# A change to a kernel

A Trainium2 kernel in raw Bass. Each change is traced through the code before it is run; then its result is given, and at the end why.

## The inputs

From the reference program:

~~~python
D_MODEL = 1024
BATCH = 1
SEQ = 256
DEPTH = 1
N_META = 16
D_MIX = 2 * D_MODEL
SSD_HEAD_DIM = 64
SSD_HEADS = 24
D_SSD = SSD_HEADS * SSD_HEAD_DIM
SSD_GROUPS = 4
SSD_STATE = 128
SSD_CONV = 4
SSD_CHUNK = 128
D_XBC = D_SSD + 2 * SSD_GROUPS * SSD_STATE
D_SC = D_MIX - D_SSD
SC_CONV = 3
D_IN = D_SSD + D_XBC + SSD_HEADS + 3 * D_SC
PEER_HEADS = 8
PEER_KEYS = 128
PEER_EXPERTS = PEER_KEYS * PEER_KEYS
PEER_TOPK = 16
PEER_QDIM = 256
PEER_HALF = PEER_QDIM // 2
PEER_BLOCK = 512
EPS = 1e-6
DEPTH_2 = 2
N_A_LAYERS = DEPTH_2 // 2
N_B_LAYERS = DEPTH_2 - N_A_LAYERS
HG_EXPAND = 128
HG_HEADS = D_MODEL // HG_EXPAND
HG_DV = D_MODEL // HG_HEADS
HG_CHUNK = 32
ATT_HEAD_DIM = 64
ATT_Q_HEADS = D_MODEL // ATT_HEAD_DIM
ATT_KV_HEADS = 2
ATT_GROUP = ATT_Q_HEADS // ATT_KV_HEADS
WINDOW = 128
D_FF = 2816
CONV_WIDTH = 3
F32 = jnp.float32
_drawn_inputs = setup_inputs
def setup_inputs(seed=0):
    out = dict(first_inputs(seed))
    for name, value in second_inputs(seed + 1).items():
        if name != "x":
            out[name + "_2"] = value
    return out
def setup_inputs(seed=0):
    import zlib
    import numpy as np
    out = dict(_drawn_inputs(seed))
    spreads = {}
    factors = {'hg_norm_2': 3.036,
     'hg_lb_logits_2': 7.027,
     'hg_out_norm_2': 5.064,
     'kv_norm_2': 8.0,
     'attn_norm_2': 8.0,
     'attn_sinks_2': 83.793,
     'ffn_norm_2': 2.838,
     'ffn_conv_b_2': 4.368,
     'final_norm_2': 22.842}
    for name, (base, spread) in spreads.items():
        noise = np.random.default_rng([zlib.crc32(name.encode()), seed]).standard_normal(out[name].shape)
        drawn = base * np.exp(spread * noise) if base else spread * noise
        out[name] = __import__('jax').numpy.asarray(drawn.astype(out[name].dtype))
    for name, factor in factors.items():
        out[name] = (out[name] * factor).astype(out[name].dtype)
    return out
~~~

## The kernel

This version passes the check below. Parts that the changes do not touch are left out, as marked.

~~~python
from contextlib import ExitStack
import numpy as np
import concourse.bass as bass
from concourse import mybir
F32 = mybir.dt.float32
F32R = mybir.dt.float32r
U32 = mybir.dt.uint32
BF16 = mybir.dt.bfloat16
ACT = mybir.ActivationFunctionType
ALU = mybir.AluOpType
AX = mybir.AxisListType
P = 128
D = 1024
KT = D // P
SEQ = 256
TT = SEQ // P
META = 16
TM = META + SEQ
# ... lines 19 to 26 left out
PH, TOPK = 8, 16
KEYS = 128
KEPT = 4
# ... lines 30 to 41 left out
N_V = N_U + KEYS
N_HG = N_V + KEYS
# ... lines 44 to 49 left out
RING = 4
# ... lines 51 to 60 left out
NVEC = sum(w for _, w in VEC.values())
# ... lines 62 to 64 left out
class Chain:
# ... lines 66 to 72 left out
    def link(self, ins):
        self.inc(ins)
        self.wait()
def steps(eng, count, unroll, body, chain=None, per=0):
# ... lines 77 to 95 left out
def build(nc, t):
    ctx = ExitStack()
    with ctx:
# ... lines 99 to 103 left out
        whi = sb("whi", RING * 1024, F32R)
        wlo = sb("wlo", RING * 1024, F32R)
        x2 = sb("x2", 2 * KT * TM, F32R)
        xhi, xlo = x2[:, 0:KT * TM], x2[:, KT * TM:2 * KT * TM]
# ... lines 108 to 110 left out
        vec = sb("vec", NVEC)
        ident = sb("ident", P)
# ... lines 113 to 115 left out
        bank = [ctx.enter_context(nc.psum_tensor(f"bank{i}", [P, 512], F32)) for i in range(8)]
# ... lines 117 to 130 left out
        hi_ready = sem("hi_ready")
        lo_ready = sem("lo_ready")
        slabs_done = sem("slabs_done")
        bank_done = sem("bank_done")
        up_evac = sem("up_evac")
        conv_begun = sem("conv_begun")
        silu_done = sem("silu_done")
        y_new = sem("y_new")
# ... lines 139 to 143 left out
        vec_in = sem("vec_in")
        act_self, dve_self = (sem(n) for n in ("act_self", "dve_self"))
        ss_done, ms_done, rt_done, rs_done = (sem(n) for n in ("ss_done", "ms_done", "rt_done", "rs_done"))
        nt_done, tr_done, nhi_done, nlo_done = (sem(n) for n in ("nt_done", "tr_done", "nhi_done", "nlo_done"))
        h_done = sem("h_done")
        out_done = sem("out_done")
        S = {}
        def s(name):
            if name not in S:
                S[name] = sem(name)
            return S[name]
# ... lines 155 to 167 left out
        def load(sp, n0, i, r, U, back=0):
# ... lines 169 to 196 left out
        def up(pe, n0, u0, i, r, U, T, t0=0, Tall=SEQ, uU=None, between=None, x_ready=None, x_free=None, banks=2,
               at_bank=None):
            n, u = at(n0, i, r, U), at(u0, i, r, U if uU is None else uU)
            q, b = slot(n0, r), (u0 + r) % banks if at_bank is None else at_bank
            pe.wait_ge(lo_ready, n + 1)
            if at_bank is not None:
                pass
            elif u0 + r >= banks:
                pe.wait_ge(up_evac, u + 3 - banks)
            elif banks == 2:
                pe.wait_ge(up_evac, u + 1)
            for k in range(KT):
                w = slice(q * 1024 + k * P, q * 1024 + (k + 1) * P)
                x = slice(k * Tall + t0, k * Tall + t0 + T)
                if x_ready is not None:
                    pe.wait_ge(nlo_done, x_ready + k + 1)
                nc.tensor.matmul(bank[b][:, 0:T], whi[:, w], xhi[:, x], start=k == 0, stop=False)
                nc.tensor.matmul(bank[b][:, 0:T], whi[:, w], xlo[:, x], start=False, stop=False)
                last = nc.tensor.matmul(bank[b][:, 0:T], wlo[:, w], xhi[:, x], start=False,
                                        stop=k == KT - 1)
                if x_free is not None and k < KT - 1:
                    last.then_inc(x_free, 1)
                if between and k == KT // 2 - 1:
                    between()
            last.then_inc(slabs_done, 1)
        def up_halves(pe, n0, u0, i, r, U, uU=None, x_ready=None, between=None):
            n, u = at(n0, i, r, U), at(u0, i, r, U if uU is None else uU)
            q, b = slot(n0, r), (u0 + r) % 2
            pe.wait_ge(hi_ready, n + 1)
            pe.wait_ge(up_evac, u + 1)
# ... lines 227 to 234 left out
            if x_ready is not None:
                pe.wait_ge(lo_ready, n + 1)
                for k in range(KT):
                    pe.wait_ge(nlo_done, x_ready + k + 1)
# ... lines 239 to 241 left out
                    if k < KT - 1:
                        short(k, False)
            else:
                for k in range(KT):
                    long(k)
                if between:
                    between()
                pe.wait_ge(lo_ready, n + 1)
# ... lines 250 to 256 stand in the diff
                x = slice(k * SEQ + tt * P, k * SEQ + (tt + 1) * P)
# ... lines 258 to 263 stand in the diff
                    nc.tensor.matmul(o, xhi[:, x], wlo[:, w], start=False, stop=False)
                    last = nc.tensor.matmul(o, xlo[:, x], whi[:, w], start=False, stop=k == KT - 1)
            last.then_inc(slabs_done, 1)
        def down_half(o, y, nh, q, first):
            w = slice(q * 1024 + nh * 512, q * 1024 + (nh + 1) * 512)
            nc.tensor.matmul(o, yhi[:, y], whi[:, w], start=first, stop=False, skip_group_check=True)
            nc.tensor.matmul(o, yhi[:, y], wlo[:, w], start=False, stop=False, skip_group_check=True)
            return nc.tensor.matmul(o, ylo[:, y], whi[:, w], start=False, stop=True, skip_group_check=True)
        def down(pe, n0, d0, i, r, U, dU=None, dr=None, first=False):
# ... lines 273 to 275 left out
            pe.wait_ge(lo_ready, n + 1)
# ... lines 277 to 281 left out
            last.then_inc(slabs_done, 1)
# ... lines 283 to 297 left out
        def down_ready(pe, z, n, d):
            pe.wait_ge(lo_ready, n + z + 1)
            pe.wait_ge(y_lo, d + z + 1)
        def end_bank(n, d, p):
            down_bank(1, n, d, p).then_inc(bank_done if p < 3 else slabs_done, 1)
        def down_last(pe, n, d, a):
# ... lines 304 to 306 left out
            if a in (T_ATT, T_OUT):
                down_bank(0, n, d, 2)
                down_bank(0, n, d, 3).then_inc(slabs_done, 1)
# ... lines 310 to 321 left out
        U_U = U_WQ + 16
        U_HG = U_U + KEYS
# ... lines 324 to 333 left out
        H_OLD, G_FINAL = arena[:, 10 * D:12 * D], arena[:, 12 * D:13 * D]
        meta_x = arena[:, 0:D]
# ... lines 336 to 338 left out
        def first_norm_sums(act):
# ... lines 340 to 343 left out
            act.wait_ge(s("meta_in"), 16)
# ... lines 345 to 348 left out
        def first_norm_scale(dve):
# ... lines 350 to 356 left out
            nc.vector.reciprocal(RS, RT).then_inc(rs_done, 1)
            dve.wait_ge(rs_done, 1)
            dve.wait_ge(s("meta_in"), 16)
# ... lines 360 to 365 left out
        def first_norm_tokens(act):
            act.wait_ge(rs_done, 1)
            act.wait_ge(s("h_in1"), 16)
            for half in range(2):
                c = slice(D + half * 512, D + (half + 1) * 512)
                nc.scalar.activation(nt[:, c], h[:, c], ACT.Copy, scale=RS[:, 1:2]).then_inc(s("nt_mid"), 1)
        def first_norm_pe(pe):
            pe.wait_ge(vec_in, 32)
            for j in range(KT):
# ... lines 375 to 378 left out
                nc.tensor.transpose(o[:, 0:P], nt[:, 2 * D + j * P:2 * D + (j + 1) * P], ident[:, :])
                for tt in range(TT):
                    last = nc.tensor.transpose(o[:, META + tt * P:META + (tt + 1) * P],
                                               nt[:, tt * D + j * P:tt * D + (j + 1) * P], ident[:, :])
                last.then_inc(tr_done, 1)
        def first_norm_hi(act):
            for j in range(KT):
# ... lines 386 to 393 stand in the diff
                                               in1=xhi[:, x].bitcast(F32), op0=ALU.mult,
                                               op1=ALU.subtract).then_inc(nlo_done, 1)
# ... lines 396 to 400 left out
        HG_COL, HG_GAIN = tiny[:, 0:KT], tiny[:, KT:2 * KT]
# ... lines 402 to 406 left out
        def add(dve, a, p):
            if p < 3:
                dve.wait_ge(bank_done, 3 * a + p + 1)
            else:
                dve.wait_ge(slabs_done, D_END[a] + RING)
# ... lines 412 to 425 left out
        def root_turned(dve, a, tt):
            dve.wait_ge(turn_rt, R_BASE[a] + tt + 1)
            nc.vector.reciprocal(TRS[:, tt:tt + 1], TRT[:, tt:tt + 1]).then_inc(turn_rs, 1)
# ... lines 429 to 591 left out
        def turn_lo(dve, a, gain, again=0):
            for j in range(KT):
# ... lines 594 to 596 left out
                nc.vector.scalar_tensor_tensor(out=xlo[:, x], in0=turned(j), scalar=gain_of(gain, j),
                                               in1=xhi[:, x].bitcast(F32), op0=ALU.mult,
                                               op1=ALU.subtract).then_inc(nlo_done, 1)
        def y_act(act, n0, d0, i, r, U, src, prev):
            d = at(d0, i, r, U)
            yq = (d0 + r) % 2
            act.wait_ge(slabs_done, at(n0, i, r, U) - prev + 1 + RING)
            nc.scalar.activation(yhi[:, yq * SEQ:(yq + 1) * SEQ], src, ACT.Copy).then_inc(y_hi, 1)
# ... lines 605 to 645 left out
        CHUNK = (slice(0, META), slice(META, META + P), slice(META + P, TM))
        CW = (META, P, P)
# ... lines 648 to 659 stand in the diff
            pe.wait_ge(h_in, 16)
# ... lines 661 to 669 stand in the diff
                up(pe, n, n, 0, 0, 4, TM - C_FROM, C_FROM, TM, banks=IN_BANKS)
        def sc_slab(m):
            return N_SC + m + (XS_T if m >= SC_FIRST else 0)
        SC_FROM = (META - 2, META - 2, META)
        def sc_pe(pe, m):
            up(pe, sc_slab(m), sc_slab(m), 0, 0, 4, TM - SC_FROM[m % 3], SC_FROM[m % 3], TM)
# ... lines 676 to 678 left out
        def z_act(act, j):
            act.wait_ge(slabs_done, N_Z + j + 1 + RING)
            if j == 0:
                act.wait_ge(up_evac, N_Z + 2)
            b = Z_SPARE.get(j, (N_Z + j) % 2)
            nc.scalar.activation(ZS[:, j * SEQ:(j + 1) * SEQ], bank[b][:, 0:SEQ], ACT.Silu)\
                .then_inc(up_evac, 1)
        def sc_act(act, m):
            n, j = sc_slab(m), m // 3
            split_hi(act, n + AHEAD, 0, 0, 4)
            if m % 3 == 0:
                act.wait_ge(slabs_done, n + 1 + RING)
                act.wait_ge(up_evac, n + 2)
                if j:
                    act.wait_ge(s("sc_prod"), j)
                nc.scalar.activation(SCC[:, 0:SEQ + 2], bank[n % 2][:, 0:SEQ + 2], ACT.Copy).then_inc(up_evac, 1)
        def sc_dve(dve, chain, m):
            n, j = sc_slab(m), m // 3
            split_lo(dve, n + AHEAD, 0, 0, 4)
            if m % 3 == 1:
                dve.wait_ge(slabs_done, n + 1 + RING)
                dve.wait_ge(up_evac, n + 2)
                chain.link(nc.vector.tensor_tensor(PR[:, 0:SEQ + 2], bank[n % 2][:, 0:SEQ + 2], SCC[:, 0:SEQ + 2], ALU.mult))
                nc.vector.tensor_scalar(CV[:, 0:SEQ], PR[:, 2:SEQ + 2], V("sc_w", 3 * j + 2), None, ALU.mult)\
                    .then_inc(up_evac, 1)
                dve.wait_ge(up_evac, n + 1 + 2)
# ... lines 705 to 710 left out
            if m % 3 == 2:
                dve.wait_ge(s("sc_prod"), j + 1)
                dve.wait_ge(slabs_done, n + 1 + RING)
                nc.vector.tensor_tensor(Y[:, j * SEQ:(j + 1) * SEQ], CV[:, 0:SEQ],
                                        bank[n % 2][:, 0:SEQ], ALU.mult).then_inc(up_evac, 1)
        def first_column(n):
            return C_FROM if isinstance(n, int) and n > XBC_T - 4 else 0
        def act_in_proj(act, chain):
# ... lines 719 to 722 left out
            act.wait_ge(vec_in, 32)
# ... lines 724 to 727 left out
            def first(n0, i, r):
                n = at(n0, i, r, 4)
                act.wait_ge(slabs_done, n + 1 + RING)
# ... lines 731 to 735 left out
            def silu(n0, i, r):
                n = at(n0, i, r, 4)
                act.wait_ge(up_evac, n + 1 + 2)
                b, c0 = (n0 + r) % 2, META if first_column(n) else 0
                dst = xbc(n - 1)[:, c0:TM] if isinstance(n, int) else XBC[:, bass.ds((n - 1) * TM, TM)]
                nc.scalar.activation(dst, CV[:, b * TM + c0:(b + 1) * TM], ACT.Silu).then_inc(silu_done, 1)
# ... lines 742 to 751 left out
                silu(n, 0, 0)
            silu(XBC_T, 0, 0)
# ... lines 754 to 761 stand in the diff
            for r in range(3):
                nc.vector.tensor_copy(SEL3[32 * r:32 * r + 32, :],
                                      ident[32 * r:32 * r + 32, 32 * r:32 * r + HEADS]).then_inc(s("sel"), 1)
            nc.vector.tensor_copy(SELR[0:HEADS, :].rearrange("p (r h) -> p r h", r=3),
                                  ident[0:HEADS, 0:32].unsqueeze(1).to_broadcast([HEADS, 3, 32])).then_inc(s("sel"), 1)
            dve.wait_ge(slabs_done, 1 + RING)
            nc.vector.tensor_scalar(DTR[0:HEADS, :], bank[0][0:HEADS, 0:TM], V("dt_bias")[0:HEADS, :], None,
                                    ALU.add).then_inc(up_evac, 1)
            def conv(i, r, n0=1):
# ... lines 771 to 774 left out
                for sh in (1, 2, 3):
                    at_out = c0 + 4 if c0 else sh
                    ins = nc.vector.scalar_tensor_tensor(
# ... lines 778 to 783 left out
                ins.then_inc(up_evac, 1)
# ... lines 785 to 792 left out
        def dve_ssd(dve, chain):
# ... lines 794 to 808 left out
            dve.sem_inc(s("acs"), 1)
            dve.wait_ge(s("dst"), 3)
            nc.vector.tensor_scalar(LDG[a, :], ident[a, 0:HEADS], EL[a, :], None, ALU.mult).then_inc(s("acs"), 1)
# ... lines 812 to 853 left out
                if g == 1:
                    split_lo(dve, N_Z + 10 + AHEAD, 0, 0, 4)
# ... lines 856 to 862 stand in the diff
                        out=YS[:, k * SEQ + (c - 1) * P:k * SEQ + c * P],
                        in0=xbc(k)[:, CHUNK[c]], scalar=V("d_skip", k),
                        in1=bank[5 + m % 2][:, x * P:(x + 1) * P],
                        op0=ALU.mult, op1=ALU.add).then_inc(s("y_out"), 1)
            for k in range(4 * GROUPS):
                m, hh = k // 2, k % 2
# ... lines 869 to 875 stand in the diff
                q = slice((k % 2) * 384, (k % 2 + 1) * 384)
                dve.wait_ge(s("ll"), k + 1)
                if k >= 2:
                    dve.wait_ge(s("y_half"), k - 1)
                nc.vector.tensor_tensor(
                    MM[:, q].rearrange("p (x l) -> p x l", l=P), LL[:, q].rearrange("p (x l) -> p x l", l=P),
                    CBM[:, (m % 2) * P:(m % 2 + 1) * P].unsqueeze(1).to_broadcast([P, 3, P]), ALU.mult)\
                    .then_inc(s("mm"), 1)
                if k - 1 in K_SC:
                    sc_dve(dve, chain, K_SC[k - 1])
                if hh and m:
# ... lines 887 to 890 left out
        def act_ssd(act, chain):
# ... lines 892 to 908 left out
            nc.scalar.activation(ELB, bank[7][:, 0:HEADS], ACT.Copy).then_inc(s("elb"), 1)
            for j in range(1, XS_T):
                split_hi(act, N_Z + j + AHEAD, 0, 0, 4)
                z_act(act, j)
                if j == 2:
                    for c in (0, 1):
# ... lines 915 to 917 left out
                        nc.scalar.activation(BTOK[0:CW[c], c * 512:(c + 1) * 512], bank[6 + c][0:CW[c], :],
                                             ACT.Copy).then_inc(s("btok"), 1)
# ... lines 920 to 924 left out
            def decays(k):
# ... lines 926 to 932 left out
                c, g, hh = 1 + k // 8, (k // 2) % 4, k % 2
# ... lines 934 to 966 left out
        def pe_ssd(pe):
# ... lines 968 to 1018 left out
            def half_r(k):
                c, g, hh = 1 + k // 8, (k // 2) % 4, k % 2
# ... lines 1021 to 1042 left out
            for k in range(4 * GROUPS):
                m, hh = k // 2, k % 2
# ... lines 1045 to 1055 left out
                for x in range(3):
                    hd = g * GH + hh * 3 + x
# ... lines 1058 to 1061 left out
                    state = S0 if c == 1 else S1
                    nc.tensor.matmul(o, XDT[:, c * DSSD + hd * HP:c * DSSD + (hd + 1) * HP], MM[:, q],
                                     start=True, stop=False)
# ... lines 1065 to 1073 stand in the diff
            for g in range(GROUPS):
                pe.wait_ge(s("sq_sum"), 2 * (g // 2) + 2)
# ... lines 1076 to 1079 left out
        def group_spread(pe):
            pe.wait_ge(s("g_rs"), 1)
            for b in range(2 * GROUPS):
                last = nc.tensor.matmul(bank[2 + b // 4][:, (b % 4) * P:(b % 4 + 1) * P],
# ... lines 1084 to 1090 stand in the diff
            pool.wait_ge(s("tri"), 32)
            nc.gpsimd.memset(BTOK[:, 0:GROUPS * NST], 0.0).then_inc(s("meta_rows"), 1)
# ... lines 1093 to 1105 left out
            nc.gpsimd.tensor_tensor(S1.rearrange("p (h d) -> p h d", d=HP), S0.rearrange("p (h d) -> p h d", d=HP),
                                    ELB.unsqueeze(2).to_broadcast([P, HEADS, HP]), ALU.mult)\
                .then_inc(s("s0e"), 1)
            for k in range(4 * GROUPS):
                c, g = 1 + k // 8, (k // 2) % 4
                q = slice((k % 2) * 384, (k % 2 + 1) * 384)
                pool.wait_ge(s("ee"), k + 1)
                if k >= 2:
                    pool.wait_ge(s("y_half"), k - 1)
                nc.gpsimd.tensor_tensor(
                    CE[:, q].rearrange("p (x l) -> p x l", l=P), EE[:, q].rearrange("p (x l) -> p x l", l=P),
                    xbc(XS_T + GROUPS + g)[:, CHUNK[c]].unsqueeze(1).to_broadcast([P, 3, P]), ALU.mult)\
                    .then_inc(s("ce"), 1)
                if k % 2 == 0 and k >= 4:
# ... lines 1120 to 1185 left out
        def dve_wout(dve):
            def normed(k):
                y = YS[:, k * SEQ:(k + 1) * SEQ]
                g = k // GT
                nc.vector.scalar_tensor_tensor(out=y, in0=y, scalar=V("ssd_norm", k),
                                               in1=bank[2 + g // 2][:, (g % 2) * SEQ:(g % 2 + 1) * SEQ],
                                               op0=ALU.mult, op1=ALU.mult).then_inc(s("y_normed"), 1)
# ... lines 1193 to 1245 left out
        def plan():
            wide = [(1.65, "half", tt, hs) if hs < 2 * PH else (2.7, "pairs", tt, hs - 2 * PH)
# ... lines 1248 to 1400 left out
        def dve_peer(dve, chain):
# ... lines 1402 to 1537 left out
            def prod(k0, i, r):
                k = at(k0, i, r, 4)
                q, b = (k0 + r) % 4, (D_V + k0 + r) % 2
                if isinstance(k, int) and k < KEPT:
                    dve.wait_ge(up_evac, U_U + KEYS - KEPT + k + 1 + 2)
# ... lines 1543 to 1547 left out
                nc.vector.tensor_tensor(PRD[:, b * SEQ:(b + 1) * SEQ], HR[:, q * SEQ:(q + 1) * SEQ], gk, ALU.mult)\
                    .then_inc(y_new, 1)
# ... lines 1550 to 1572 left out
        def pool_peer(pool):
# ... lines 1574 to 1576 left out
            for a in range(TOPK):
                nc.gpsimd.memset(SIXTEEN[:, a * NHK:(a + 1) * NHK], float(a)).then_inc(s("sixteen"), 1)
# ... lines 1579 to 1587 stand in the diff
            spill_at = N_WQ + 8
            straight = N_Z + XS_T
            for n in range(RING, straight):
                load(sp, n, 0, 0, 4)
            steps(sp, spill_at - straight, 4, lambda i, r: load(sp, straight, i, r, 4))
            sp.wait_ge(turn_nt, NT_BASE[T_WQ + 1])
            sp.wait_ge(turn_nb, 1)
            sp.dma_start(t["h_spill"], h[:, :]).then_inc(s("h_spilled"), 16)
            lead = RING + AHEAD
            steps(sp, N_U + lead - spill_at, 4, lambda i, r: load(sp, spill_at, i, r, 4))
            for q in range(4):
                sp.sem_inc(spill_sem(q), 16)
# ... lines 1600 to 1603 left out
            def put(i, r):
                sp.wait_ge(up_evac, at(U_U, i, r, 4) + 1 + 2)
                sp.dma_start(act_dram(i, r), HR[:, r * SEQ:(r + 1) * SEQ]).then_inc(spill_sem(r), 16)
# ... lines 1607 to 1614 left out
            def fetch(k0, i, r):
                q = (k0 + r + 3) % 4
                sp.wait_ge(y_new, at(k0, i, r, 4))
                sp.dma_start(HR[:, q * SEQ:(q + 1) * SEQ], act_dram(i, r, k0 - 1)).then_inc(spill_sem(q), 16)
# ... lines 1619 to 1646 left out
        QK = [c(HG_H * SEQ), c(HG_H * SEQ)]
# ... lines 1648 to 1650 left out
        ONR = c(P)
# ... lines 1652 to 1654 left out
        OSS, OMS, ORT, ORS = (c(16) for _ in range(4))
        ONC = c(1)
        CKN = c(HG_H * SEQ)
        OO, OSQ = QK[0], QK[1]
# ... lines 1659 to 1667 left out
        HG_BANKS = 4
        def pe_hgrn(pe):
            turn_pe_late(pe, T_HG)
# ... lines 1671 to 1676 stand in the diff
                up_wide(pe, N_HG + 16 + k // 8 * 8, k % 8, s("v_out") if k == 8 else None)
            def level(x):
# ... lines 1679 to 1682 left out
                def bank_free(b):
                    if before is not None:
# ... lines 1685 to 1694 left out
                for hc in range(2 * HG_H):
                    if hc % 4 == 0:
                        bank_free(hc // 4)
                    q = slice(hc * P, (hc + 1) * P)
# ... lines 1699 to 1708 stand in the diff
            for x in LEVEL_ORDER:
                level(x)
                for k in AFTER[x]:
                    wide(k)
# ... lines 1713 to 1725 left out
            def wide_last(nh):
                for z in range(2):
                    n = N_HG + 16 + 14 + z
                    q = slot(n, 0)
                    if nh == 0:
                        pe.wait_ge(lo_ready, n + 1)
                    w = slice(q * 1024 + nh * 512, q * 1024 + (nh + 1) * 512)
                    for tt in range(TT):
# ... lines 1734 to 1738 left out
                        if nh and tt:
                            last.then_inc(slabs_done, 1)
# ... lines 1741 to 1764 left out
        def halves(ap, half):
            return ap.rearrange("p (t a h) -> p a t h", t=TT, a=2)[:, half]
        def act_hgrn(act, chain):
            act.wait_ge(s("hg_gain"), 1)
            turn_act_late(act, T_HG, HG_GAIN)
            split_hi(act, N_HG - 1 + AHEAD, 0, 0, 4)
# ... lines 1771 to 1773 left out
            split_hi(act, N_HG + AHEAD, 0, 0, 4)
            square_u(act, 2)
# ... lines 1776 to 1781 stand in the diff
                    split_hi(act, N_HG + 2 + j + AHEAD, 0, 0, 4)
                act.wait_ge(up_evac, U_HG + j + 1 + 2)
                f = slice(j * SEQ, (j + 1) * SEQ)
                nc.scalar.activation(FG[:, f], FG[:, f], ACT.Sigmoid).then_inc(s("f_sig"), 1)
            for j in range(8):
                split_hi(act, N_HG + 8 + j + AHEAD, 0, 0, 4)
# ... lines 1788 to 1792 left out
                if j == 4:
                    act.wait_ge(up_evac, U_HG + 12 + 2)
                if j >= 4:
                    act.wait_ge(slabs_done, N_HG + 8 + j + 1 + RING)
                    nc.scalar.activation(QQ[:, j * SEQ:(j + 1) * SEQ], bank[(U_HG + j) % HG_BANKS][:, 0:SEQ], ACT.Copy)\
                        .then_inc(up_evac, 1)
# ... lines 1799 to 1818 left out
            def roots(half):
                act.wait_ge(s("o_ms"), half + 1)
                nc.scalar.activation(halves(ORT, half), halves(OMS, half), ACT.Sqrt).then_inc(s("o_rt"), 1)
            def gates(half):
                for tt in range(TT):
                    b = 2 * tt + half
                    if half and tt:
                        act.wait_ge(slabs_done, N_HG + 32 + RING)
# ... lines 1827 to 1830 left out
            def y(j):
                act.wait_ge(s("o_tr"), 2 * (j // 4) + j % 2 + 1)
                act.wait_ge(slabs_done, N_HGO + j - 2 + 1 + RING)
                yq = (D_HGO + j) % 2
                nc.scalar.activation(yhi[:, yq * SEQ:(yq + 1) * SEQ], turned_y(j), ACT.Copy, scale=ONC)\
                    .then_inc(y_hi, 1)
            def slot_free(k):
                if k == 8:
                    act.wait_ge(slabs_done, N_HG + 16 + 8 + RING)
# ... lines 1840 to 1866 left out
        def bound_logits(dve, chain):
            l0, l1 = V("lb_logits", 0, 8), V("lb_logits", 8, 8)
            chain.link(nc.vector.tensor_tensor(LBM, l0, l1, ALU.max))
            nc.vector.tensor_tensor(LBE[:, 0:8], l0, LBM, ALU.subtract).then_inc(s("lb_x"), 1)
            nc.vector.tensor_tensor(LBE[:, 8:16], l1, LBM, ALU.subtract).then_inc(s("lb_x"), 1)
        def lower_bounds(dve, chain):
            dve.wait_ge(s("lb_e"), 1)
            chain.link(nc.vector.tensor_tensor(LBS, LBE[:, 0:8], LBE[:, 8:16], ALU.add))
            chain.link(nc.vector.reciprocal(LBS, LBS))
# ... lines 1876 to 1882 stand in the diff
            split_lo(dve, N_HG - 1 + AHEAD, 0, 0, 4)
            split_lo(dve, N_HG + AHEAD, 0, 0, 4)
            lower_bounds(dve, chain)
            factor_dve(dve, T_HG)
            def taken(j, out):
                if j == 0:
                    dve.wait_ge(s("row_ready"), 1)
                dve.wait_ge(slabs_done, N_HG + j + 1 + RING)
                nc.vector.tensor_tensor(out, bank[(U_HG + j) % HG_BANKS][:, 0:SEQ], ROW, ALU.mult)\
                    .then_inc(up_evac, 1)
# ... lines 1893 to 1908 left out
            def differences(x):
                m = span_of(x)
                if x >= 2:
                    dve.wait_ge(s("level_mm"), 16 * (PLACE_OF[x - 2] + 1))
                e = QK[x % 2].rearrange("p (b w) -> p b w", w=2 * m)
                c3 = CUM.rearrange("p (b w) -> p b w", w=2 * m)
                k3 = CKN.rearrange("p (b w) -> p b w", w=2 * m)
                ref = c3[:, :, m - 1:m].to_broadcast([P, HG_H * SEQ // (2 * m), m])
                nc.vector.tensor_tensor(e[:, :, m:2 * m], c3[:, :, m:2 * m], ref, ALU.subtract)\
                    .then_inc(s("dcum"), 1)
# ... lines 1919 to 1932 stand in the diff
                    dve.wait_ge(s("logf"), 1)
                    for hd in range(HG_H):
# ... lines 1935 to 1942 stand in the diff
                m = span_of(x)
                dve.wait_ge(s("e_q"), x + 1)
# ... lines 1945 to 1964 left out
            dve.wait_ge(up_evac, U_HG + 16 + 2)
            dve.wait_ge(s("q_silu"), 3)
            dve.wait_ge(s("scores_zero"), 1)
            dve.wait_ge(s("hg_in"), 48)
# ... lines 1969 to 1981 left out
            def sums(half):
# ... lines 1983 to 1987 left out
                                            AX.X, ALU.add).then_inc(s("o_ss"), 1)
                dve.wait_ge(s("o_ss"), 2 * half + 2)
                nc.vector.tensor_scalar(halves(OMS, half), halves(OSS, half), 1.0 / P, EPS, ALU.mult, ALU.add)\
                    .then_inc(s("o_ms"), 1)
            def normed(half):
                dve.wait_ge(s("o_rt"), half + 1)
                chain.link(nc.vector.reciprocal(halves(ORS, half), halves(ORT, half)))
                for tt in range(TT):
                    b = 2 * tt + half
                    q = slice(b * 512, (b + 1) * 512)
                    nc.vector.tensor_tensor(
                        OO[:, q].rearrange("p (h d) -> p h d", d=P),
                        bank[4 + b][:, :].rearrange("p (h d) -> p h d", d=P),
                        ORS[:, 4 * b:4 * b + 4].unsqueeze(2).to_broadcast([P, 4, P]), ALU.mult)\
                        .then_inc(s("o_norm"), 1)
            def gated(half):
                for tt in range(TT):
                    b = 2 * tt + half
                    q = slice(b * 512, (b + 1) * 512)
                    dve.wait_ge(s("o_norm"), 2 * half + tt + 1)
                    dve.wait_ge(s("g_out"), 2 * half + tt + 1)
                    nc.vector.tensor_tensor(OO[:, q], OO[:, q], GS[:, q], ALU.mult).then_inc(s("o_gated"), 1)
            def y(j):
                dve.wait_ge(y_hi, D_HGO + j + 1)
                yq = (D_HGO + j) % 2
                nc.vector.scalar_tensor_tensor(out=ylo[:, yq * SEQ:(yq + 1) * SEQ], in0=turned_y(j), scalar=ONC,
                                               in1=yhi[:, yq * SEQ:(yq + 1) * SEQ].bitcast(F32), op0=ALU.mult,
                                               op1=ALU.subtract).then_inc(y_lo, 1)
# ... lines 2016 to 2025 stand in the diff
                split_lo(dve, N_HGO + j + AHEAD, 0, 0, 4)
        def pool_hgrn(pool):
            split_lo_pool(pool, N_V + KEYS - 2 + AHEAD)
            pool.wait_ge(y_new, KEYS)
            pool.dma_start(GROW, t["final_norm"]).then_inc(s("hg_in"), 16)
            pool.dma_start(MASK, t["tables"][:, TAB_LEVEL:TAB_LEVEL + len(LEVELS) * P]).then_inc(s("hg_in"), 16)
            pool.dma_start(ONR, t["hg_out_norm"]).then_inc(s("hg_in"), 16)
# ... lines 2033 to 2038 left out
            for j in range(4, 8):
                q = slice(j * SEQ, (j + 1) * SEQ)
                pool.wait_ge(up_evac, U_HG + 8 + j + 1 + 2)
# ... lines 2042 to 2121 left out
        def dve_ffn(dve, f, chain):
# ... lines 2123 to 2127 left out
            def body(n, u, d, i, j, first=False, last=False):
# ... lines 2129 to 2146 left out
                for sh in (1, 2):
                    ins = nc.vector.scalar_tensor_tensor(
# ... lines 2149 to 2308 left out
            def y(j):
                if j >= 4:
                    act.wait_ge(s("att"), j + 1)
                y_act(act, N_WO + j, D_WO + j, 0, 0, 4, col(ATT, 0, j, 4), 2)
# ... lines 2313 to 2403 left out
            def y(j):
                y_dve(dve, D_WO + j, 0, 0, 4, col(ATT, 0, j, 4))
# ... lines 2406 to 2436 left out
        def dve_output(dve):
            dve.wait_ge(s("hg_in"), 48)
# ... lines 2439 to 2460 left out
        def sp_block2(sp):
            done = N_V + KEYS + RING + AHEAD
            steps(sp, N_SLABS - done, 4, lambda i, r: load(sp, done, i, r, 4))
        @block.sync
        def _(sp):
            sp.dma_start(h[:, 0:D], t["x"][:, 0:D]).then_inc(h_in, 16)
# ... lines 2467 to 2473 stand in the diff
            for q, ready, count in ((slice(0, D), turn_nt, NT_BASE[T_OUT] + 1),
                                    (slice(D, D + 512), turn_nt, NT_BASE[T_OUT] + 2),
                                    (slice(D + 512, 2 * D), turn_nb, 2)):
                sp.wait_ge(ready, count)
                sp.dma_start(t["out"][:, q], nt[:, q]).then_inc(out_done, 16)
            sp.wait_ge(out_done, 48)
        @block.tensor
        def _(pe):
            pe.sem_inc(slabs_done, RING)
            pe.sem_inc(up_evac, 2)
            pe_mixer(pe)
            pe_wout(pe)
            pe_rest(pe)
        @block.scalar
# ... lines 2488 to 2496 stand in the diff
            act_rest(act, chain)
# ... lines 2498 to 2602 left out
~~~

## The check

Each version is built for the chip and then run in the instruction-level simulator with its race detector on. The run must end, and the outputs must be finite and agree with the reference within bounds. A version can fail by a data race, a semaphore race, a deadlock, NaN or inf, wrong values, a read of memory that it has not written, or a refusal by the build. The simulator fills memory that was never written with NaN and refuses most reads of bytes that still belong to an earlier tile. The race detector takes semaphore waits and drains, with what follows from them, as order. Queue order serves between TensorE's matmuls and transposes, except in the row-tile case below; on another engine it does not order a compute instruction's write after an earlier compute instruction's read, whatever the distance. It also counts as data races, when nothing orders them, two engines on one PSUM bank and 32-partition quadrant, reads included; two matmuls from different row tiles of one tiling mode into one bank and quadrant; and two Pool instructions in which different Q7 cores both read or both write the same 16 partitions, the cores being counted from each operand's start partition. A wait on an engine's compute instruction covers its earlier compute instructions. Most reads of SBUF or PSUM bytes last written under another tensor's name are refused, padding included.

## Change 1, to the kernel above

~~~diff
--- before.py
+++ after.py
@@ -250,7 +250,7 @@
                 for k in range(KT):
                     last = short(k, k == KT - 1)
             last.then_inc(slabs_done, 1)
-        def up_wide(pe, n0, k, bank_free=None):
+        def up_wide(pe, n0, k, bank_free=None, banks_out=None):
             q = slot(n0 + k, 0)
             pe.wait_ge(lo_ready, n0 + k + 1)
             for tt in range(TT):
@@ -258,6 +258,8 @@
                 for nh in range(2):
                     if bank_free is not None:
                         pe.wait_ge(bank_free, 2 * tt + nh + 1)
+                    if banks_out is not None:
+                        pe.wait_ge(up_evac, banks_out[2 * tt + nh])
                     o = bank[2 * tt + nh][:, :]
                     w = slice(q * 1024 + nh * 512, q * 1024 + (nh + 1) * 512)
                     nc.tensor.matmul(o, xhi[:, x], whi[:, w], start=k == 0, stop=False)
@@ -386,8 +388,8 @@
                 act.wait_ge(tr_done, j + 1)
                 nc.scalar.activation(xhi[:, j * TM:(j + 1) * TM], bank[j][:, 0:TM], ACT.Copy,
                                      scale=V("g_mix", j)).then_inc(nhi_done, 1)
-        def first_norm_lo(dve):
-            for j in range(KT):
+        def first_norm_lo(dve, j0, j1):
+            for j in range(j0, j1):
                 x = slice(j * TM, (j + 1) * TM)
                 dve.wait_ge(nhi_done, j + 1)
                 nc.vector.scalar_tensor_tensor(out=xlo[:, x], in0=bank[j][:, 0:TM], scalar=V("g_mix", j),
@@ -648,12 +650,39 @@
         def xbc(k):
             return XBC[:, k * TM:(k + 1) * TM]
         def dve_setup(dve, chain):
+            nc.vector.memset(meta_x, 0.0).then_inc(s("meta_zero"), 1)
             nc.vector.memset(tiny[:, :], 0.0).then_inc(s("setup"), 1)
             dve.wait_ge(s("setup"), 1)
             nc.vector.memset(LEAST, 1e-37).then_inc(s("setup"), 1)
             nc.vector.memset(yhi[:, :].bitcast(F32), 0.0).then_inc(s("warm"), 1)
         IN_BANKS = 4
         C_FROM = META - 4
+        def w_of(w, n, k):
+            return w[:, n * 1024 + k * P:n * 1024 + (k + 1) * P]
+        def x_of(x, k):
+            return x[:, k * TM:(k + 1) * TM]
+        def first_slab_pe(pe):
+            pe.wait_ge(hi_ready, 1)
+            pe.wait_ge(nlo_done, 1)
+            for k in range(KT):
+                pe.wait_ge(nhi_done, k + 1)
+                nc.tensor.matmul(bank[0][:, 0:TM], w_of(whi, 0, k), x_of(xhi, k), start=k == 0, stop=False)
+            pe.wait_ge(lo_ready, 1)
+            for k in range(KT):
+                nc.tensor.matmul(bank[0][:, 0:TM], w_of(wlo, 0, k), x_of(xhi, k), start=False, stop=False)
+            for k in range(KT):
+                pe.wait_ge(nlo_done, k + 1)
+                last = nc.tensor.matmul(bank[0][:, 0:TM], w_of(whi, 0, k), x_of(xlo, k), start=False, stop=k == KT - 1)
+            last.then_inc(slabs_done, 1)
+        def second_slab_pe(pe):
+            pe.wait_ge(hi_ready, 2)
+            for k in range(KT):
+                nc.tensor.matmul(bank[1][:, 0:TM], w_of(whi, 1, k), x_of(xhi, k), start=k == 0, stop=False)
+                nc.tensor.matmul(bank[1][:, 0:TM], w_of(whi, 1, k), x_of(xlo, k), start=False, stop=False)
+            pe.wait_ge(lo_ready, 2)
+            for k in range(KT):
+                last = nc.tensor.matmul(bank[1][:, 0:TM], w_of(wlo, 1, k), x_of(xhi, k), start=False, stop=k == KT - 1)
+            last.then_inc(slabs_done, 1)
         def pe_in_proj(pe):
             zeros = yhi[:, :].bitcast(BF16)
             pe.wait_ge(s("warm"), 1)
@@ -661,9 +690,9 @@
             for _ in range(11):
                 nc.tensor.matmul(bank[7][:, :], zeros[:, 0:P], zeros[:, 0:512], start=True, stop=True)
             first_norm_pe(pe)
-            pe.wait_ge(nlo_done, 2)
-            up(pe, 0, 0, 0, 0, 4, TM, 0, TM, x_ready=0, banks=IN_BANKS)
-            for r in range(4):
+            first_slab_pe(pe)
+            second_slab_pe(pe)
+            for r in range(1, 4):
                 up(pe, 1, 1, 0, r, 4, TM, 0, TM, banks=IN_BANKS)
             steps(pe, XBC_T - 8, 4, lambda i, r: up(pe, 5, 5, i, r, 4, TM, 0, TM, banks=IN_BANKS))
             for n in range(XBC_T - 3, XBC_T + 1):
@@ -754,8 +783,9 @@
         def dve_in_proj(dve, chain):
             first_norm_scale(dve)
             dve.wait_ge(vec_in, 32)
+            first_norm_lo(dve, 0, 1)
             split_lo(dve, 0, 0, 0, 4)
-            first_norm_lo(dve)
+            first_norm_lo(dve, 1, KT)
             split_lo(dve, 1, 0, 0, 4)
             split_lo(dve, 2, 0, 0, 4)
             split_lo(dve, AHEAD, 0, 0, 4)
@@ -856,7 +886,7 @@
             split_lo(dve, N_Z + 11 + AHEAD, 0, 0, 4)
             def group_out(m):
                 c, g = 1 + m // 4, m % 4
-                dve.wait_ge(s("y_mm"), m + 1)
+                dve.wait_ge(s("y_half"), 2 * (m + 1))
                 for x in range(GT):
                     k = g * GT + x
                     nc.vector.scalar_tensor_tensor(
@@ -869,7 +899,7 @@
                 if hh == 0:
                     dve.wait_ge(s("cb"), m + 1)
                     if m >= 2:
-                        dve.wait_ge(s("y_mm"), m - 1)
+                        dve.wait_ge(s("y_half"), 2 * (m - 1))
                     nc.vector.tensor_tensor(CBM[:, (m % 2) * P:(m % 2 + 1) * P], bank[4][:, 0:P], TRI, ALU.mult)\
                         .then_inc(s("cbm"), 1)
                     dve.wait_ge(s("cbm"), m + 1)
@@ -1065,9 +1095,6 @@
                     last = nc.tensor.matmul(o, state[:, hd * HP:(hd + 1) * HP], CE[:, q],
                                             start=False, stop=True)
                 last.then_inc(s("y_half"), 1)
-                if hh:
-                    pe.wait_ge(s("y_half"), k + 1)
-                    pe.sem_inc(s("y_mm"), 1)
             sc_pe(pe, 11)
             pe.wait_ge(s("y_out"), 6 * GROUPS)
         def group_sums(pe):
@@ -1084,7 +1111,6 @@
                                         GRS[:, b:b + 1].to_broadcast([P, P]), ident[:, :], start=True, stop=True)
             last.then_inc(s("g_bc"), 1)
         def pool_ssd(pool):
-            nc.gpsimd.memset(meta_x, 0.0).then_inc(s("meta_zero"), 1)
             pool.wait_ge(s("meta_in"), 16)
             pool.dma_start(TRI, t["tables"][:, TAB_TRIU:TAB_TRIU + P]).then_inc(s("tri"), 16)
             pool.dma_start(iota[:, :], t["iota"]).then_inc(s("tri"), 16)
@@ -1579,9 +1605,15 @@
             for k in range(E1):
                 if pool_splits(k):
                     split_lo_pool(pool, N_U + k + AHEAD)
-            pool.wait_ge(y_new, KEPT + 13 * D // SEQ)
-            pool.dma_start(H_OLD, t["h_spill"]).then_inc(s("turn_in"), 16)
-            pool.dma_start(G_FINAL, t["g_final"]).then_inc(s("turn_in"), 16)
+            back_at = KEPT + 13 * D // SEQ
+            for x in range(8):
+                pool.wait_ge(y_new, back_at + 4 * x)
+                q = slice(x * SEQ, (x + 1) * SEQ)
+                pool.dma_start(H_OLD[:, q], t["h_spill"][:, q]).then_inc(s("turn_in"), 16)
+            for x in range(4):
+                pool.wait_ge(y_new, back_at + 32 + 4 * x)
+                q = slice(x * SEQ, (x + 1) * SEQ)
+                pool.dma_start(G_FINAL[:, q], t["g_final"][:, q]).then_inc(s("turn_in"), 16)
             pool.dma_start(HG_COL, t["g_final"][0:1, :].rearrange("a (j p) -> p (a j)", p=P),
                            allow_slow_non_contiguous=True).then_inc(s("turn_in"), 16)
         def sp_peer_loads(sp):
@@ -1671,6 +1703,8 @@
             up(pe, N_HG, U_HG, 0, 0, 4, SEQ, x_ready=lo_base(T_HG), banks=HG_BANKS)
             up(pe, N_HG + 1, U_HG + 1, 0, 0, 4, SEQ, banks=HG_BANKS)
             up(pe, N_HG + 2, U_HG + 2, 0, 0, 4, SEQ, banks=HG_BANKS)
+            pe.wait_ge(s("hg_in"), 48)
+            nc.tensor.transpose(bank[7][:, SEQ:SEQ + P], ONR, ident[:, :])
             row_pe(pe, T_HG)
             steps(pe, 13, 4, lambda i, r: up(pe, N_HG + 3, U_HG + 3, i, r, 4, SEQ, banks=HG_BANKS))
             def wide(k):
@@ -1699,10 +1733,7 @@
                     a, b = (KK[:, q], QQ[:, q]) if x == 8 else (qk[:, q], qk[:, q])
                     nc.tensor.matmul(bank[4 + hc // 4][:, (hc % 4) * P:(hc % 4 + 1) * P], a, b,
                                      start=True, stop=True).then_inc(s("level_mm"), 1)
-            pe.wait_ge(s("hg_in"), 48)
-            nc.tensor.transpose(bank[7][:, 0:P], ONR, ident[:, :]).then_inc(s("onr_tr"), 1)
-            pe.wait_ge(up_evac, U_HG + 16 + 2)
-            wide(0)
+            up_wide(pe, N_HG + 16, 0, banks_out={(U_HG + j) % HG_BANKS: U_HG + j + 1 + 2 for j in range(12, 16)})
             wide(1)
             pe.wait_ge(s("q_silu"), 3)
             pe.wait_ge(s("onc"), 1)
@@ -1776,6 +1807,7 @@
             square_u(act, 3)
             roots_act(act, T_HG)
             row_act(act, T_HG)
+            nc.scalar.activation(ONC, bank[7][:, SEQ:SEQ + 1], ACT.Copy).then_inc(s("onc"), 1)
             split_hi(act, N_HG + 1 + AHEAD, 0, 0, 4)
             for j in range(8):
                 if j < 6:
@@ -1876,7 +1908,7 @@
             chain.link(nc.vector.tensor_tensor(LB, LBE[:, 0:8], LBS, ALU.mult))
             chain.link(nc.vector.tensor_scalar(LB1, LB, -1.0, 1.0, ALU.mult, ALU.add))
         def dve_hgrn(dve, chain):
-            dve.wait_ge(s("turn_in"), 48)
+            dve.wait_ge(s("turn_in"), 16 * 13)
             nc.vector.tensor_tensor(HG_GAIN, V("hg_norm", 0, KT), HG_COL, ALU.mult).then_inc(s("hg_gain"), 1)
             turn_dve_late(dve, T_HG, HG_GAIN, G_FINAL)
             dve.wait_ge(lo_ready, N_HG - 1 + AHEAD)
@@ -1919,14 +1951,15 @@
                 nc.vector.tensor_tensor(e[:, :, 0:m], k3[:, :, 0:m], ref, ALU.subtract).then_inc(s("dcum"), 1)
             for j in range(8):
                 split_lo(dve, N_HG + 8 + j + AHEAD, 0, 0, 4)
-                if j == 4:
+                if j == 5:
                     dve.wait_ge(s("logk"), 1)
                     dve.wait_ge(s("cum"), 8)
                     nc.vector.tensor_tensor(CKN, CUM, CKN, ALU.subtract).then_inc(s("ckn"), 1)
-                if j in (5, 6):
+                if j == 6:
                     dve.wait_ge(s("ckn"), 1)
                     dve.wait_ge(s("hg_pool"), TT)
-                    differences(j - 5)
+                    differences(0)
+                    differences(1)
                 if j < 4:
                     taken(8 + j, QQ[:, j * SEQ:(j + 1) * SEQ])
                 if j == 3:
@@ -1935,8 +1968,6 @@
                         q = slice(hd * SEQ, (hd + 1) * SEQ)
                         nc.vector.tensor_tensor_scan(CUM[:, q], V("one").to_broadcast([P, SEQ]), FG[:, q], 0.0,
                                                      ALU.mult, ALU.add).then_inc(s("cum"), 1)
-            dve.wait_ge(s("onr_tr"), 1)
-            nc.vector.tensor_copy(ONC, bank[7][:, 0:1]).then_inc(s("onc"), 1)
             def split(k):
                 split_lo(dve, N_HG + 16 + k + AHEAD, 0, 0, 4)
             def q_side(x):
@@ -2016,10 +2047,10 @@
             sums(0)
             sums(1)
             normed(0)
+            gated(0)
+            y(0)
             normed(1)
-            gated(0)
             split(15)
-            y(0)
             gated(1)
             for j in range(7):
                 y(j + 1)
@@ -2467,7 +2498,7 @@
             sp.dma_start(h[:, D:2 * D], t["x"][:, D:2 * D]).then_inc(s("h_in1"), 16)
             sp.wait_ge(h_in, 16)
             load(sp, 0, 0, 0, 4)
-            sp.wait_ge(vec_in, 32)
+            sp.wait_ge(s("meta_in"), 16)
             for n in range(1, RING):
                 load(sp, n, 0, 0, 4)
             rest_of_kernel_loads(sp)
@@ -2488,9 +2519,9 @@
         def _(act):
             act.sem_inc(silu_done, 2)
             act.dma_start(ident[:, :], t["ident"]).then_inc(vec_in, 16)
-            act.dma_start(vec[:, :], t["vec"]).then_inc(vec_in, 16)
             act.wait_ge(s("meta_zero"), 1)
             act.dma_start(meta_x[0:META, :], t["meta"]).then_inc(s("meta_in"), 16)
+            act.dma_start(vec[:, :], t["vec"]).then_inc(vec_in, 16)
             chain = Chain(act, act_self)
             act_mixer(act, chain)
             act_wout(act)
~~~

### Trace

1. Hunks in order.
- `up_wide` gains `banks_out`, waits on `up_evac` for banks 0 to 3.
- `first_norm_lo` takes a range; `nlo_done`, banks 0 to 7.
- `dve_setup` zeroes `meta_x` on the Vector engine; `pool_ssd` loses that memset.
- `first_slab_pe` and `second_slab_pe` replace two `up` calls: slots 0 and 1, banks 0 and 1.
- `dve_in_proj` puts lo tile 0 before `split_lo` of slab 0.
- `y_mm` is replaced by `y_half`; its PE wait and increment go.
- `H_OLD` and `G_FINAL` arrive in 8 + 4 pieces; `turn_in` target becomes 16 * 13.
- The `ONR` transpose moves early into bank 7 columns 256 to 383; `ONC` is now written by ScalarE; `onr_tr` goes.
- `wide(0)` becomes `up_wide(..., banks_out=...)`.
- `CKN` moves to j = 5, both `differences` to j = 6.
- `gated(0)` and `y(0)` move before `normed(1)`.
- SP waits for `meta_in`; the `vec` DMA is issued after the `meta` one.

2. Start-up. Can the meta DMA meet the memset? The memset increments `meta_zero`, and ScalarE has `act.wait_ge(s("meta_zero"), 1)` before its DMA. Readers wait for `meta_in` 16, which follows both. Pool now opens with `pool.wait_ge(s("meta_in"), 16)` and needs nothing of its own before it. The DVE memset is its first instruction and waits for nothing, so there is no cycle. `vec_in` still receives 16 + 16, and all printed waits ask for 32, so the new issue order cannot satisfy one early. SP's loads of slabs 1 to 3 read neither `vec` nor `ident`.

3. First slab and bank 0. Bank 0 holds transpose tile 0, read by ScalarE for xhi and by VectorE for xlo. The PE waits for `nlo_done` 1; that instruction waited for `nhi_done` 1. Both readers are finished before the `start=True` matmul into `bank[0][:, 0:TM]`. TM is 272, within 512 columns. For k = 0, 1, ..., 7 the xhi slice is covered by `nhi_done` k + 1. whi slot 0 is covered by `hi_ready` 1, wlo slot 0 by `lo_ready` 1, and xlo tile k by `nlo_done` k + 1. Three products per k, one start, one stop, one `slabs_done` increment: the same sum in another order.

4. Second slab. Bank 1 needs lo tile 1 finished; slab 0 ended behind `nlo_done` 8. The old `up` with u0 + r = 1 and banks = 4 took neither `up_evac` branch, so no evacuation wait is lost. The loop `range(1, 4)` issues slabs 2, 3 and 4; slab 4 reuses bank 0 and waits for up_evac 4 + 3 - 4 = 3, past the priming 2. The numbering stays whole.

5. Could the Vector queue block here? `first_norm_lo(dve, 0, 1)` waits for `nhi_done` 1, which needs `tr_done` 1 from the PE, which comes before `first_slab_pe`. The slab then waits for `lo_ready` 1, which DVE gives after lo tile 0. The ScalarE order of `split_hi` 0 and the xhi tiles is in omitted lines; neither waits on the PE's slab work in printed lines, so no cycle appears.

6. `y_mm` to `y_half`. The PE increments `y_half` once per k, k = 0 to 15. Group m ends at k = 2m + 1, so `y_half` is 2(m + 1): m = 0 gives 2, m = 3 gives 8, m = 7 gives 16. The CBM reuse at m = 2 waits for 2(m - 1) = 2, group 0 finished. The increment sits on the matmul itself, so it means completion. No printed wait on `y_mm` remains.

7. Pieces of `H_OLD`. `back_at` is 4 + 52 = 56, the old threshold. The pieces wait for 56, 60, ..., 84; then 88, 92, 96, 100; all below KEYS = 128. Each is no earlier than before, so no WAR order is lost. 8 * 256 = 2D and 4 * 256 = D: complete coverage. Thirteen DMAs give 208, which `dve_hgrn` awaits. Does Pool owe a split meanwhile? `pool_hgrn` opens with `N_V + KEYS - 2 + AHEAD`, near the end of that phase, after y_new 100 is reachable.

8. `ONR` and `ONC`. The transpose waits for `hg_in` 48, three Pool DMAs behind `y_new` KEYS, which precede this phase. It follows an `up` that awaited all eight lo tiles, so the turned data has been used by its printed hi/lo readers. `row_pe` follows on the PE and `row_act` precedes the `ONC` copy on ScalarE; their bodies are left out, but the row's handoff covers the earlier transpose, since a wait on an engine's compute instruction covers its earlier compute instructions. A later start flag in bank 7 clears bits and not data, as the Trainium skill's PSUM page states. The first level's matmuls into bank 7 follow the PE's wait for `onc` 1. For the readers of `ONC`: PE waits for `onc` 1, ScalarE `y` waits for `o_tr`, and DVE `y` waits for `y_hi`. The chain closes.

9. `banks_out`. For j = 12 to 15, (U_HG + j) % 4 takes each bank once. The value U_HG + j + 3 is the count after j's evacuation, and all four are ScalarE copies in order, entered behind `up_evac` U_HG + 14. Every bank is awaited before its first matmul, so no shared-bank read remains.

10. `differences`. CKN is made at j = 5 after `logk` and eight scans, which were issued at j = 3. At j = 6 it waits for `ckn` and `hg_pool`. The pair still gives four `dcum` increments in the same order, before q sides. A ScalarE wait on `dcum` inside its j loop would matter, but those lines are not printed.

11. Reordered ending. `gated(0)` needs `o_norm` 1 and 2 from `normed(0)` and `g_out` 1 and 2. Its operands are OO quarters 0 and 2; `normed(1)` writes quarters 1 and 3, disjoint. `y(0)` needs ScalarE's y(0), hence `o_tr` 1 and slab N_HGO - 2 done. `wide_last` needs the lo parts of its own two slabs, not split 15, which is AHEAD further. The open question is bank use: `normed(1)` reads banks 5 and 7, and transposes of half 0 may now run before it. If `turned_y` for half 0, or the first down product, used those banks, this would be a conflict; an `o_norm` 4 wait on the PE ahead of the transposes of half 0 would be a cycle. The PE lines and `turned_y` are omitted, so neither is shown. The o_tr formula gives half 0 two groups of its own, which fits banks its own half has freed.

12. Weighing. No printed line gives a fault. The riskiest new access is the first-slab matmul into bank 0, closed by `pe.wait_ge(nlo_done, 1)`. The residual risk is the early half-0 turn against `normed(1)` on banks 5 and 7, a race possible only through unprinted lines. The forecast is a pass.

Verdict before the run: it passes the check (chance of passing: 71 in 100).

### Result

The version failed with a data race.

~~~text
PsumBankConflict: PSUM bank conflict (core 0): DVE READ(bank5) and the earlier PE WRITE(bank5) both use PSUM bank 5, partitions 0-31, and nothing orders them: the earlier instruction is PE instruction #7607 and engine DVE is only synchronized with PE instructions through #7597.
Prior Instruction I-3750 :  PE Matmult out=[dt.float32@bank5_set:[[512, 128], [1, 512]]] in=[dt.float32r@whi_set+1536:[[4096, 128], [1, 512]], dt.float32r@ylo_set:[[512, 128], [1, 128]]] start_tensor_calc=False stop_tensor_calc=True tile_size=(128, 128) tile_position=(0, 0) 
Current Instruction I-10144 : DVE TensorTensor wait:S[dve_self]>=354 out=[dt.float32@arena_set+19968:[[32768, 128], [1, 512]]] in=[dt.float32@bank5_set:[[512, 128], [1, 512]], dt.float32@arena_set+27828:[[32768, 128], [1, 4], [0, 128]]] op=AluOpType.mult  update:S[o_norm]++1
~~~

## Trying a fix

Step 11 names this conflict as its open case. I-10144 is `normed(1)` at tt = 0, reading bank 5; DVE has seen PE only through #7597. PE #7607, a down product reading `ylo`, was released by the early `y(0)`. That line must follow `normed(1)`, so `y_lo` covers both bank reads.

~~~diff
--- before.py
+++ after.py
@@ -2049,6 +2049,6 @@
             normed(0)
             gated(0)
+            normed(1)
             y(0)
-            normed(1)
             split(15)
             gated(1)
~~~

The `y_lo` increment of `y(0)` now comes after both `normed(1)` reads, of banks 5 and 7, and `down_half` needs that `ylo`. `gated(0)` keeps its early place, and `y(0)` still precedes `split(15)`. Counts are unchanged, and `normed(1)` stood before `y(0)` in the passing kernel too. What remains is the half-0 turn beside `normed(1)`; it likely uses banks outside 4 to 7, since the down sums grow there while later `y(j)` still read turned tiles. Chance of passing: 88 in 100.

The patched version passed the check.

The pass confirms that placing `y(0)` behind `normed(1)` is enough; the patched version was not run on a chip. It cures the fault: the order is real. It gives up the overlap of half 0's first lo part and down product with `normed(1)`, while `gated(0)` stays early. The forecast guessed at left-out lines for the turned tiles' banks and for sums in banks 4 to 7; the pass does not prove that layout.

## Why change 1 failed

The check's rule on two engines in one PSUM bank and quadrant, reads included, decides the case. Before the change `normed(1)` stood ahead of `y(0)` on the Vector queue, so a PE wait for the `y_lo` increment of `y(0)` covered both bank reads. A chip could be harmed too: the Trainium skill's PSUM page says such collisions raise an error and give wrong reads, and the down product may already have replaced the unread values.

The trace in hindsight. Step 11 named the conflict, then set it aside with "fits banks its own half has freed". That speaks for the turned tiles only and leaves the first down product unanswered. Step 12 kept just the early turn as the residual risk and forecast a pass.

The printed order gave the warning. `y(0)` ends in `.then_inc(y_lo, 1)`, the semaphore that `down_ready` waits for, and the change moved it ahead of two PSUM reads that it used to cover. A bank count also pressed: the down output is 2 token tiles by 1024 columns, four banks, and the half-0 turned tiles are 4 by 256 columns, two more. Only six banks lie outside 5 and 7, so without another wait safety needed every one of them to be free for this use.

The place that step 12 ranked riskiest, bank 0 in the first slab, was closed by `pe.wait_ge(nlo_done, 1)`.

To carry over. When an instruction whose increment releases another engine moves ahead of PSUM accesses on its own queue, list the accesses that the increment used to cover. For each one whose bank and quadrant the released instructions touch, find another wait that orders the two, or leave the increment behind that access, as the patch does.
